# A change to a kernel

A Trainium2 kernel in Tile. Each change is traced through the code before it is run; then its result is given, and at the end why.

## The inputs

From the reference program:

~~~python
D_MODEL = 1024
BATCH = 1
SEQ = 256
DEPTH = 2
N_EVEN = (DEPTH + 1) // 2
N_ODD = DEPTH // 2
POOL_WINDOWS = (2, 4, 8, 16)
POOL_GROUPS = 4
POOL_WIDTH = D_MODEL // 2
POOL_GDIM = POOL_WIDTH // POOL_GROUPS
SGU_GROUPS = 4
SGU_WIDTH = D_MODEL // 2
SGU_GDIM = SGU_WIDTH // SGU_GROUPS
SGU_CHUNK = 128
EVEN_IN = POOL_WIDTH + 2 * SGU_WIDTH
EVEN_MIX = POOL_WIDTH + SGU_WIDTH
NSA_HEADS = 8
NSA_KV_GROUPS = 2
NSA_HPG = NSA_HEADS // NSA_KV_GROUPS
NSA_HEAD_DIM = 64
NSA_WIDTH = NSA_HEADS * NSA_HEAD_DIM
NSA_KV_WIDTH = NSA_KV_GROUPS * NSA_HEAD_DIM
CMP_BLOCK = 32
CMP_STRIDE = 16
CMP_HIDDEN = 128
SEL_BLOCK = 64
SEL_TOPK = 16
WINDOW = 512
Q_BLOCK = 128
FORCE_SCORE = 1.0e4
ROPE_THETA = 500000.0
ROPE_DIM = NSA_HEAD_DIM // 4
RET_HEADS = 4
RET_HEAD_DIM = 128
RET_WIDTH = RET_HEADS * RET_HEAD_DIM
RET_CHUNK = 128
RET_THETA = 10000.0
ODD_IN = NSA_WIDTH + 6 * NSA_KV_WIDTH + 3 * NSA_HEADS + 4 * RET_WIDTH
ODD_MIX = NSA_WIDTH + RET_WIDTH
NEG_INF = -1.0e30
N_MOD = 9
def setup_inputs(seed=0):
    out = dict(first_inputs(seed))
    for name, value in second_inputs(seed + 1).items():
        if name != "x":
            out[name + "_2"] = value
    return out
def setup_inputs(seed=0):
    import zlib
    import numpy as np
    out = dict(_drawn_inputs(seed))
    spreads = {}
    factors = {'ev_sgu_ln_g': 2.706,
     'ev_sgu_ln_b': 6.956,
     'od_cmp_k_pos': 8.0,
     'norm_g_2': 4.208,
     'da_subln_2': 8.0,
     'ga_q_norm_2': 8.0,
     'ga_k_norm_2': 8.0}
    for name, (base, spread) in spreads.items():
        noise = np.random.default_rng([zlib.crc32(name.encode()), seed]).standard_normal(out[name].shape)
        drawn = base * np.exp(spread * noise) if base else spread * noise
        out[name] = __import__('jax').numpy.asarray(drawn.astype(out[name].dtype))
    for name, factor in factors.items():
        out[name] = (out[name] * factor).astype(out[name].dtype)
    return out
~~~

## The kernel

This version passes the check below. Parts that the changes do not touch are left out, as marked.

~~~python
import math
from contextlib import contextmanager
import numpy as np
import concourse.bass as bass
import concourse.tile as tile
from concourse import mybir
F32 = mybir.dt.float32
F32R = mybir.dt.float32r
I32 = mybir.dt.int32
AF = mybir.ActivationFunctionType
ALU = mybir.AluOpType
AX = mybir.AxisListType
PSUM = bass.MemoryType.PSUM
P = 128
D = 1024
KD = D // P
T = 256
F = 2816
NF = F // P
# ... lines 20 to 44 stand in the diff
        nc, wp = self.nc, self.wp
        raw = wp.tile([P, 1024], F32, name="raw", tag="raw", bufs=RAW)
        nc.sync.dma_start(raw, src)
        hi = wp.tile([P, 1024], F32R, name="whi", tag="hi", bufs=RING)
        lo = wp.tile([P, 1024], F32R, name="wlo", tag="lo", bufs=RING)
        nc.scalar.copy(hi, raw)
        nc.vector.tensor_sub(lo, raw, hi.bitcast(F32))
        return (hi.rearrange("p (a b) -> p a b", a=a), lo.rearrange("p (a b) -> p a b", a=a))
    def mm3(self, out, lh, ll, rh, rl, first, last):
        mm = self.nc.tensor.matmul
        mm(out, lh, rh, start=first, stop=False)
        mm(out, lh, rl, start=False, stop=False)
        mm(out, ll, rh, start=False, stop=last)
# ... lines 58 to 64 left out
        nc.vector.tensor_scalar(m, ss, scale, eps, op0=ALU.mult, op1=ALU.add)
# ... lines 66 to 68 left out
    def square_sum(self, x, weight=1.0):
# ... lines 70 to 80 left out
    def residual(self, y, tt, g, eps, weight=1.0):
        nc = self.nc
        x = self.x[tt]
        ss = self.square_sum(y, weight)
        yg = []
        for n in range(2):
            t = self.t("bt", name="yg")
            nc.vector.tensor_tensor(t, y[n], g[:, n * 512:n * 512 + 512], op=ALU.mult)
            yg.append(t)
        r = self.power(ss, eps / weight ** 2)
        for n in range(2):
            h = slice(n * 512, n * 512 + 512)
            nc.vector.scalar_tensor_tensor(x[:, h], yg[n], r, x[:, h], op0=ALU.mult, op1=ALU.add)
    def rms(self, tt):
        nc = self.nc
# ... lines 96 to 148 stand in the diff
        res = []
        for k in range(KD):
            ps = self.t(tag, name="tps")[:, :n]
            for tt in range(ntt):
                nc.tensor.transpose(ps[:, tt * P:tt * P + P], src(tt, k), self.ident)
            t = self.t(out, dt=F32R, name="yhl")
            hi, lo = t[:, :n], t[:, n:]
            nc.scalar.copy(hi, ps)
            nc.vector.tensor_sub(lo, ps, hi.bitcast(F32))
            res.append((hi, lo))
        return res
# ... lines 160 to 162 left out
        nc.scalar.activation(t, g, AF.Tanh, scale=0.5)
# ... lines 164 to 168 left out
    def parts(self, tag, h, n):
        nc = self.nc
        hh = self.t(tag, dt=F32R, name="hh")[:, :n]
        nc.scalar.copy(hh, h)
# ... lines 173 to 179 stand in the diff
            hh, hl = parts
            for tt in tts:
                for n in range(2):
# ... lines 183 to 223 stand in the diff
                w = self.weight(down(0, f // 2), 2)
# ... lines 225 to 249 stand in the diff
    def project_steps(self, xt, tts, w, n, ps, tail=0):
        wts = []
        def part(kp, i, kk):
            k = 2 * kp + kk
            s = slice(tts[i] * P, tts[i] * P + P)
            wt = wts[kp]
            self.mm3(ps[i][:, :n], xt[k][0][:, s], xt[k][1][:, s], wt[0][:, kk, :n], wt[1][:, kk, :n], k == 0, k == KD - 1)
        m, q = len(tts), KD // 2
        for kp in range(q - tail):
# ... lines 259 to 263 left out
        for kp in range(q - tail, q):
# ... lines 265 to 271 left out
    def project_streams(self, xt, w, ps):
        wts = [None] * 4
        for s in range(2):
            banks = ps(s)
            for kp in range(KD // 2):
                if s == 0:
                    wts[kp] = self.weight(w(kp), 2)
                for kk in range(2):
                    k = 2 * kp + kk
                    for i in range(2):
                        c = slice((2 * s + i) * P, (2 * s + i) * P + P)
# ... lines 283 to 292 stand in the diff
        for tt in range(4):
            self.x.append(cp.tile([P, D], F32, name=f"x{tt}"))
        for tt in range(2):
            nc.sync.dma_start(self.x[tt], a["x"][tt])
        self.ident = cp.tile([P, P], F32, name="ident")
# ... lines 298 to 304 left out
    def col(self, base):
        return lambda k: self.cols[:, base + k:base + k + 1]
# ... lines 307 to 323 left out
        for tt in range(2):
# ... lines 325 to 337 left out
    def ada_setup(self):
        nc, cp = self.nc, self.cp
# ... lines 340 to 346 stand in the diff
        self.ada_done = 0
    def ada(self, n):
        nc = self.nc
        for _ in range(n):
# ... lines 351 to 365 left out
    def modulation(self, l, k, s):
        assert self.ada_done >= (l * 9 + k + 2) * KD
        return (lambda kk: self.mcol[:, l, k + 1, s, kk:kk + 1], lambda kk: self.mcol[:, l, k, s, kk:kk + 1])
    def gates(self, l, k, streams, tag):
        nc = self.nc
        assert self.ada_done >= (l * 9 + k + 3) * KD
        b = C_NORMG + (l * 6 + 2 * (k // 3) + 1) * 8
        out = []
# ... lines 374 to 380 stand in the diff
                                        gc[:, 4 * h:4 * h + 4].unsqueeze(2).to_broadcast([P, 4, P]), op=ALU.mult)
                ps = self.t(tag, name="gps")
                nc.tensor.matmul(ps, self.ones, d.rearrange("p a b -> p (a b)"), start=True, stop=True)
                nc.scalar.copy(g[:, h * 512:h * 512 + 512], ps)
            out.append(g)
        return out
    def gelu2(self, out, x, n):
# ... lines 388 to 392 left out
        nc.scalar.activation(s, s, AF.Tanh, scale=math.sqrt(2 / math.pi))
# ... lines 394 to 404 stand in the diff
        for tt in range(2):
            v = self.t("av", name="v")
            self.gelu2(v, pv[tt], 512)
            bs = self.st(6)
# ... lines 409 to 427 left out
        sb = self.t("cst", (1, 512), name="sgu_b")
        nc.sync.dma_start(sb, a["sgu_b"])
        av = []
        for tt in range(2):
            t = self.t("av", name="a")
            nc.scalar.copy(t, pa[tt])
            av.append(t)
# ... lines 435 to 441 stand in the diff
            d = self.t("df", (P, T), name="diff")
# ... lines 443 to 449 stand in the diff
            nc.scalar.activation(t[:, :T], ps2, AF.Copy, scale=sc)
            nc.vector.scalar_tensor_tensor(t[:, T:], ps2, sc, t[:, :T].bitcast(F32), op0=ALU.mult, op1=ALU.subtract)
# ... lines 452 to 458 stand in the diff
            u = self.t("u", (P, T))
            self.gelu2(u, ps, T)
            ut.append(u)
            d = pool(c)
            if c:
                yt.append(pool_out(c - 1, last))
            last = d
# ... lines 466 to 472 stand in the diff
                nc.tensor.matmul(o, self.ones[:1], sb[:, gs], start=False, stop=True)
            y = self.t("df", (P, T), name="yb")
# ... lines 475 to 478 left out
            yt.append((t[:, :T], t[:, T:]))
# ... lines 480 to 487 stand in the diff
        x1, x2 = xv[:, :, :half], xv[:, :, half:2 * half]
# ... lines 489 to 496 left out
        nc.vector.tensor_tensor(x1, x1, t[1], op=ALU.subtract)
# ... lines 498 to 507 stand in the diff
                t = self.t("L", name="z" + name)[:, :n]
                nc.scalar.activation(t, ps[tt][:, :n], AF.Copy, scale=scale)
                z[name].append(t)
        def chunk(*args):
# ... lines 512 to 518 stand in the diff
        mask = self.t("msk", (P, T), name="mask")
# ... lines 520 to 529 left out
        for tt in range(2):
# ... lines 531 to 533 left out
        for tt in range(2):
            self.rope_half(z["q"][tt], 8, 64, 8, 64, tt)
        chunk(2, "wg", 280)
        for tt in range(2):
# ... lines 538 to 541 left out
        kt = [[self.t("L", (P, 2, T), name="kt") for _ in range(2)] for _ in range(2)]
# ... lines 543 to 547 left out
        qt = []
# ... lines 549 to 562 left out
        def compress(i):
# ... lines 564 to 576 left out
            blk = self.t("A", (P, 16, 2, 15), name="blk")
            for g in range(2):
                base = src[g]
# ... lines 580 to 593 stand in the diff
                    nc.scalar.activation(kct[r, par].rearrange("p g n -> p (g n)"), ps[r], AF.Copy, scale=0.5)
            else:
                for g in range(2):
# ... lines 597 to 603 stand in the diff
        def ret_steps():
# ... lines 605 to 620 left out
        for _ in range(2):
# ... lines 622 to 628 left out
        yc = [self.t("L", name="yc") for _ in range(2)]
        state = {}
        def scores_cmp(t):
# ... lines 632 to 648 left out
            pc = self.t("A", (P, 8, 32), name="pc")
            nc.gpsimd.memset(pc, 0.0)
            nc.vector.tensor_tensor(pc[:, :, :15], scp, cf.unsqueeze(2).to_broadcast([P, 8, 15]), op=ALU.mult)
# ... lines 652 to 658 stand in the diff
            nc.scalar.copy(pct, ps)
            state["pct", t] = pct
            state["o", t] = self.t("o", (P, 8, 64))
        def scores(t, h):
            nk = t + 1
            ts = slice(t * P, t * P + P)
            gate = z["wg"][t][:, 256:280].rearrange("p (h c) -> p h c", c=3)
# ... lines 666 to 679 left out
            state[t, h] = pt
# ... lines 681 to 687 stand in the diff
            pT = self.t("A", (P, 2, T), name="pT")
            if h % 2:
                nc.vector.tensor_copy(pT[:, :, :nk * P], tps[:, :, :nk * P])
# ... lines 691 to 711 left out
        for _ in ret:
# ... lines 713 to 716 left out
        yd = [self.t("L", name="yd") for _ in range(2)]
        sr = []
        for h in range(4):
# ... lines 720 to 726 left out
            s = self.t("A", name="rs")[:, :384]
            dc = decay[h // 2][:, h % 2]
            nc.vector.tensor_tensor(s[:, :T], ps[:, :T], dc, op=ALU.mult)
# ... lines 730 to 736 stand in the diff
                s = sr[h]
                if tt == 0:
                    nc.tensor.matmul(po[:, h], s[:, :P], z["rv"][0][:, hs], start=True, stop=True)
# ... lines 740 to 742 left out
            for h in range(4):
                bs = self.st(6)
                nc.vector.bn_stats(bs, po[:, h])
                nc.vector.bn_aggr(mv[:, 2 * h:2 * h + 2], bs)
            r = self.rstd(mv.rearrange("p (h c) -> p c h", c=2)[:, 1], 4, 1.0, 1e-5)
# ... lines 748 to 756 stand in the diff
        nc.tensor.matmul(ps, q, k, start=True, stop=True)
        nm, s = self.st(1), self.st(1)
        nc.vector.tensor_reduce(nm, ps, axis=AX.X, op=ALU.max, negate=True)
        p = self.t("A", name="p")[:, :nk]
        nc.scalar.activation(p, ps, AF.Exp, bias=nm, accum_out=s)
        return p, s
# ... lines 763 to 769 stand in the diff
        nc.scalar.copy(pT[:, :n], tps[:, :n])
        for j, kt in enumerate(kts):
            nc.tensor.matmul(o, pT[:, j], v(kt), start=j == 0, stop=j == n - 1)
    def da_mixer(self):
# ... lines 774 to 787 stand in the diff
# ... lines 788 to 791 left out
        nlam = self.t("nlam", (P, 1))
        nc.vector.tensor_tensor(nlam, le[:, 1:2], le[:, 0:1], op=ALU.subtract)
        nc.vector.tensor_single_scalar(nlam, nlam, 0.2, op=ALU.subtract)
        sub = self.t("sub", (P, 1))
        nc.sync.dma_start(sub, a["subln"])
# ... lines 797 to 803 stand in the diff
            z = self.t("rz", (P, T), name="z")
            zs = self.t("rz", (P, T), name="zs")
            scale = 0.125 if which == 0 else 1.0
# ... lines 807 to 823 left out
        po, s0s, probs, ys, yt = {}, {}, {}, {}, []
        def keys(qt):
            return (0, 1, 2, 3) if qt < 2 else (2, 3)
        def att_scores(h, qt):
# ... lines 828 to 834 left out
            nc.vector.scalar_tensor_tensor(c1, c1, s0, nlam, op0=ALU.mult, op1=ALU.mult)
            nc.vector.tensor_copy(s0s[h][:, qt:qt + 1], s0)
            nc.vector.scalar_tensor_tensor(p0, p1, c1, p0, op0=ALU.mult, op1=ALU.add)
# ... lines 838 to 852 stand in the diff
# ... lines 853 to 857 left out
# ... lines 858 to 864 stand in the diff
            nc.scalar.activation(hi, ps, AF.Copy, scale=sub)
            nc.vector.scalar_tensor_tensor(lo, ps, sub, hi.bitcast(F32), op0=ALU.mult, op1=ALU.subtract)
            yt.append((hi, lo))
# ... lines 868 to 870 left out
        for n in range(len(seq) + 1):
# ... lines 872 to 876 left out
            if n >= 1:
                h, qt = seq[n - 1]
                att_values(h, qt)
                if qt == 3:
                    finish(h)
# ... lines 882 to 890 stand in the diff
        sv = src.rearrange("p (h w) -> p h w", w=w)
# ... lines 892 to 894 left out
        sb = cs[:, 1].rearrange("p (m two) -> p m two", two=2)
# ... lines 896 to 902 left out
    def ga_mixer(self):
        nc, a = self.nc, self.a
        cs = self.t("cs", (P, 2, 2, P))
# ... lines 906 to 912 stand in the diff
            nc.scalar.copy(z, ps)
            zv = z.rearrange("p (h d) -> p h d", d=P)
            sq = self.t("z", name="sq")[:, :w]
# ... lines 916 to 926 left out
# ... lines 927 to 933 stand in the diff
                v.append(t)
            src = [heads(ps[i][:, :T], 2, 2 * s + i, 1) for i in range(2)]
# ... lines 936 to 952 stand in the diff
                nc.vector.tensor_copy(t, tp)
                qT.append(t)
            yield
        for _ in query_steps(0):
# ... lines 957 to 959 left out
        po, sm, probs = {}, {}, {}
        def att_scores(hb, hh, qt):
            probs[hb, hh, qt], s = self.scores(qT[hb * 4 + hh][:, qt * P:qt * P + P], kt[hb], 512)
            if hh == 0:
                sm[hb, qt] = self.st(4)
# ... lines 965 to 971 stand in the diff
        seq = [(hb, hh, qt) for hb in range(2) for qt in range(2) for hh in range(4)]
        for n in range(len(seq) + 1):
            if n < len(seq):
                att_scores(*seq[n])
            if n < 6:
# ... lines 977 to 986 stand in the diff
            for tt in range(out.shape[0]):
                self.nc.sync.dma_start(out[tt], self.x[tt])
            return True
# ... lines 990 to 1022 stand in the diff
            for i in range(2):
                k = 6 * i
                n = 1 if l == 1 and i == 1 else 2
                if n == 2:
# ... lines 1027 to 1053 stand in the diff
    Program(tc, a, stop).run()
# ... lines 1055 to 1092 left out
        lo = np.maximum(t + 1 - w, 0)
# ... lines 1094 to 1106 left out
    tt = np.arange(T).reshape(2, P).T[:, :, None]
# ... lines 1108 to 1119 left out
    qk = w[:, :2048].reshape(D, 16, P)[:, :, perm].reshape(D, 2048)
# ... lines 1121 to 1152 left out
~~~

## The check

Each version is built for the chip and then run in the instruction-level simulator with its race detector on. The run must end, and the outputs must be finite and agree with the reference within bounds. A version can fail by a data race, a semaphore race, a deadlock, NaN or inf, wrong values, a read of memory that it has not written, or a refusal by the build. The simulator fills memory that was never written with NaN and refuses most reads of bytes that still belong to an earlier tile. Tile gives a tile its slot at its first write; tiles of one tag take their slots in the order in which the code first writes them, while other ready work may be reordered; a deadlock over slots is found when the kernel is built.

## Change 1, to the kernel above

~~~diff
--- before.py
+++ after.py
@@ -20,25 +20,30 @@
 EPS = 1e-6
 BIG = 1.0e30
 RAW, RING, TAIL = 3, 5, 3
+BANKS = {"t": 2, "p": 2, "S": 3, "o": 1}
+SHARED = {"xt": 16, "full": 2, "xs": 3}
 NCOL = 32 + 4 + 144 + 96
 C_MIXPRE, C_FFNPRE, C_PSCALE, C_ADAB, C_NORMG = 0, 16, 32, 36, 180
 class Program:
     def __init__(self, tc, a, stop=None):
         self.tc, self.nc, self.a, self.stop = tc, tc.nc, a, stop
     @contextmanager
-    def phase(self, name, psum, sbuf):
-        tc = self.tc
-        self.bufs = {**psum, **sbuf}
-        with tc.tile_pool(name=name + "_p", bufs=1, space=PSUM, reuse_waits="tile") as pp, \
-                tc.tile_pool(name=name + "_s", bufs=1, reuse_waits="tile") as sp:
-            self.pp, self.sb, self.psum = pp, sp, psum
+    def phase(self, name, sbuf):
+        with self.tc.tile_pool(name=name, bufs=1, reuse_waits="tile") as self.sb:
+            self.bufs = sbuf
             yield
     def t(self, tag, shape=(P, 512), dt=F32, name=None):
         name = name or tag
-        if isinstance(self.bufs[tag], str):
-            tag = self.bufs[tag]
-        pool = self.pp if tag in self.psum else self.sb
-        return pool.tile(list(shape), dt, name=name, tag=tag, bufs=self.bufs[tag])
+        pool, bufs = self.sb, self.bufs
+        if tag in BANKS:
+            pool, bufs = self.pp, BANKS
+        elif tag in SHARED:
+            pool, bufs = self.cp, SHARED
+        elif isinstance(bufs[tag], str):
+            tag = bufs[tag]
+            if tag in SHARED:
+                pool, bufs = self.cp, SHARED
+        return pool.tile(list(shape), dt, name=name, tag=tag, bufs=bufs[tag])
     def st(self, n=1):
         return self.stp.tile([P, 8], F32, name="st", tag="st", bufs=40)[:, :n]
     def weight(self, src, a):
@@ -96,53 +101,85 @@
         x = self.x[tt]
         halves = [x[:, n * 512:n * 512 + 512] for n in range(2)]
         r = self.power(self.square_sum(halves), EPS)
-        t = self.cp.tile([P, D], F32, name="xs", tag="xs", bufs=3)
+        t = self.t("xs", (P, D))
         for n in range(2):
             nc.vector.tensor_scalar(t[:, n * 512:n * 512 + 512], halves[n], r, None, op0=ALU.mult)
         self.xs[tt] = t
-    def update(self, y, g, eps, weight=1.0, last=False):
-        for tt in range(len(y)):
-            self.residual(y[tt], tt, g[tt // 2], eps, weight)
-            if last:
-                self.nc.sync.dma_start(self.a["out"][tt], self.x[tt])
-            elif tt == 1:
-                for i in range(2):
-                    self.rms(i)
-    def norm_t(self, streams, tag):
-        nc = self.nc
-        two = len(streams) == 2
-        res = []
+    def streams_of(self, i):
+        l, k = divmod(i, 2)
+        if l < 2:
+            return [(self.col((C_FFNPRE if k else C_MIXPRE) + 8 * l), None)]
+        l, k = divmod(i - 4, 3)
+        return [self.modulation(l, 3 * k, s) for s in range(1 if i == 9 else 2)]
+    def next_norm(self):
+        self.at += 1
+        self.coming, self.fresh = [], True
         for _ in range(KD):
-            if two:
-                res.append((self.t("xt", dt=F32R, name="xh"), self.t("xt", dt=F32R, name="xl")))
+            if self.at >= 4 and self.at < 9:
+                self.coming.append((self.t("xt", dt=F32R, name="xh"), self.t("xt", dt=F32R, name="xl")))
             else:
                 t = self.t("xt", dt=F32R, name="xhl")
-                res.append((t[:, :T], t[:, T:]))
-        for si, (acol, bcol) in enumerate(streams):
-            sc = []
-            for tt in (2 * si, 2 * si + 1):
-                if tt not in self.xs:
-                    self.rms(tt)
-                sc.append(self.xs.pop(tt))
-            for k0 in range(0, KD, 2):
-                ps = self.t(tag, (P, 2, T), name="tps")
-                for k in range(2):
-                    for tt in range(2):
-                        nc.tensor.transpose(ps[:, k, tt * P:tt * P + P], sc[tt][:, (k0 + k) * P:(k0 + k + 1) * P], self.ident)
-                for k in range(2):
-                    kk = k0 + k
-                    hi, lo = res[kk]
-                    if two:
-                        hi, lo = hi[:, si * T:si * T + T], lo[:, si * T:si * T + T]
-                    if bcol is None:
-                        nc.scalar.activation(hi, ps[:, k], AF.Copy, scale=acol(kk))
-                        nc.vector.scalar_tensor_tensor(lo, ps[:, k], acol(kk), hi.bitcast(F32), op0=ALU.mult, op1=ALU.subtract)
-                    else:
-                        full = self.t("full", (P, T))
-                        nc.scalar.activation(full, ps[:, k], AF.Identity, scale=acol(kk), bias=bcol(kk))
-                        nc.vector.tensor_copy(hi, full)
-                        nc.vector.tensor_tensor(lo, full, hi.bitcast(F32), op=ALU.subtract)
-        return res
+                self.coming.append((t[:, :T], t[:, T:]))
+    def norm_t(self, si, tag="t"):
+        nc = self.nc
+        streams = self.streams_of(self.at)
+        acol, bcol = streams[si]
+        sc = []
+        for tt in (2 * si, 2 * si + 1):
+            if tt not in self.xs:
+                self.rms(tt)
+            sc.append(self.xs.pop(tt))
+        for k0 in range(0, KD, 2):
+            ps = self.t(tag, (P, 2, T), name="tps")
+            for k in range(2):
+                for tt in range(2):
+                    last = nc.tensor.transpose(ps[:, k, tt * P:tt * P + P], sc[tt][:, (k0 + k) * P:(k0 + k + 1) * P], self.ident)
+            for k in range(2):
+                kk = k0 + k
+                hi, lo = self.coming[kk]
+                if len(streams) == 2:
+                    hi, lo = hi[:, si * T:si * T + T], lo[:, si * T:si * T + T]
+                if bcol is None:
+                    nc.scalar.activation(hi, ps[:, k], AF.Copy, scale=acol(kk))
+                    nc.vector.scalar_tensor_tensor(lo, ps[:, k], acol(kk), hi.bitcast(F32), op0=ALU.mult, op1=ALU.subtract)
+                else:
+                    full = self.t("full", (P, T))
+                    nc.scalar.activation(full, ps[:, k], AF.Identity, scale=acol(kk), bias=bcol(kk))
+                    nc.vector.tensor_copy(hi, full)
+                    nc.vector.tensor_tensor(lo, full, hi.bitcast(F32), op=ALU.subtract)
+        return last
+    def take(self):
+        self.fresh = False
+        return self.coming
+    def update(self, part, n, y, g, eps, weight=1.0):
+        last = len(y) - 2
+        def parts(tt, r):
+            for i in r:
+                part(tt, i)
+        def res(tt):
+            self.residual(y[tt], tt, g[tt // 2], eps, weight)
+            if self.at == 9:
+                self.nc.sync.dma_start(self.a["out"][tt], self.x[tt])
+        def x_norm():
+            if self.at < 9:
+                self.rms(0)
+                self.rms(1)
+                if not self.fresh:
+                    self.next_norm()
+                return self.norm_t(0)
+        parts(0, range(n))
+        parts(1, range(n))
+        if last:
+            parts(2, range(n))
+        res(0)
+        res(1)
+        ins = x_norm()
+        if last:
+            parts(3, range(n // 2))
+            with self.tc.issue_after(ins.ins):
+                parts(3, range(n // 2, n))
+            res(2)
+            res(3)
     def split_t(self, src, ntt, tag, out):
         nc = self.nc
         n = ntt * P
@@ -173,7 +210,7 @@
         hl = self.t(tag, dt=F32R, name="hl")[:, :n]
         nc.vector.tensor_sub(hl, h, hh.bitcast(F32))
         return hh, hl
-    def ffn256(self, xt, gate, up, down, ada=0):
+    def ffn256(self, xt, gate, up, down, ada=0, after=None):
         acc = None
         held = []
         def lower(f, parts, w, tts):
@@ -183,41 +220,51 @@
                     s = slice(tt * P, tt * P + P)
                     self.mm3(acc[tt][n], hh[:, s], hl[:, s], w[0][:, n], w[1][:, n], f == 0, f == NF - 1)
         for f in range(NF):
-            ps = self.t("gu", (P, 2, T))
+            ps = self.t("tp"[f % 2], (P, 2, T), name="gu")
             for j, src in enumerate((gate(f), up(f))):
                 w = self.weight(src, 8)
                 for k in range(KD):
                     self.mm3(ps[:, j], w[0][:, k], w[1][:, k], xt[k][0], xt[k][1], k == 0, k == KD - 1)
             parts = self.parts("hp", self.hidden("tmp", ps[:, 0], ps[:, 1], T), T)
             if acc is None:
-                acc = [[self.t("acc", name="y") for _ in range(2)] for _ in range(2)]
+                acc = [[self.t(b, name="y") for b in bs] for bs in ("SS", "So")]
             if f in range(1, NF - TAIL + 1):
                 lower(*held.pop(0), range(2))
             held.append((f, parts, self.weight(down(f), 2)))
             self.ada(ada * (f + 1) // NF - ada * f // NF)
-        for tt in range(2):
-            for h in held:
-                lower(*h, (tt,))
-        return acc
-    def ffn512(self, xt, gate, up, down, ada=0):
+        if after:
+            after()
+        return lambda tt, i: lower(*held[i], (tt,)), TAIL, acc
+    def ffn512(self, xt, gate, up, down, ada=0, first=(0,), between=None):
         acc = None
         hid, prev, w = [], None, None
+        start = []
+        def upper(ps, wt, h):
+            for j in range(2):
+                for k in range(KD):
+                    self.mm3(ps[j][:, h], wt[j][0][:, k], wt[j][1][:, k], xt[k][0][:, h], xt[k][1][:, h], k == 0, k == KD - 1)
         def lower(f, parts, w):
             hh, hl = parts
             for tt in range(4):
                 s = slice(tt * P, tt * P + P)
                 self.mm3(acc[tt], hh[:, s], hl[:, s], w[0][:, f % 2], w[1][:, f % 2], f == 0, f == NF - 1)
+        def banks(f):
+            return [self.t("tp"[f % 2], name="gu") for _ in range(2)], [self.weight(src, 8) for src in (gate(f), up(f))]
+        for f in range(2):
+            start.append(banks(f))
+        for i, si in enumerate(first):
+            for b in start:
+                upper(*b, slice(si * T, si * T + T))
+            if i == 0:
+                between()
         for f in range(NF):
-            ps = [self.t("gu") for _ in range(2)]
-            wt = [self.weight(src, 8) for src in (gate(f), up(f))]
-            for h in ((slice(0, T), slice(T, 2 * T)) if f < 2 else (slice(0, 2 * T),)):
-                for j in range(2):
-                    for k in range(KD):
-                        self.mm3(ps[j][:, h], wt[j][0][:, k], wt[j][1][:, k], xt[k][0][:, h], xt[k][1][:, h], k == 0, k == KD - 1)
+            ps, wt = start[f] if f < 2 else banks(f)
+            if f >= 2:
+                upper(ps, wt, slice(0, 2 * T))
             hid.append(self.hidden("hid", ps[0], ps[1], 512))
             parts = self.parts("tmp", hid[-1], 512)
             if acc is None:
-                acc = [self.t("acc", name="y0") for _ in range(4)]
+                acc = [self.t(b, name="y0") for b in "SSSo"]
             if prev:
                 lower(*prev)
             if f % 2 == 0:
@@ -225,25 +272,24 @@
             prev = (f, parts, w)
             self.ada(ada // 2 * (f + 1) // NF - ada // 2 * f // NF)
         lower(*prev)
-        acc1 = [self.t("gu", name="y1") for _ in range(4)]
-        tail = NF - 8
+        acc1 = [self.t(b, name="y1") for b in "ttpp"]
+        tail = NF - 2 * TAIL
         held = []
+        def part(tt, i):
+            f, parts, w = held[i]
+            s = slice(tt * P, tt * P + P)
+            self.mm3(acc1[tt], parts[0][:, s], parts[1][:, s], w[0][:, f % 2], w[1][:, f % 2], f == 0, f == NF - 1)
         for f in range(NF):
             parts = self.parts("tmp" if f < tail else "hid", hid[f], 512)
             if f % 2 == 0:
                 w = self.weight(down(1, f // 2), 2)
+            held.append((f, parts, w))
             if f < tail:
                 for tt in range(4):
-                    s = slice(tt * P, tt * P + P)
-                    self.mm3(acc1[tt], parts[0][:, s], parts[1][:, s], w[0][:, f % 2], w[1][:, f % 2], f == 0, False)
+                    part(tt, 0)
+                held.pop()
                 self.ada(ada // 2 * (f + 1) // tail - ada // 2 * f // tail)
-            else:
-                held.append((f, parts, w))
-        for tt in range(4):
-            s = slice(tt * P, tt * P + P)
-            for f, parts, w in held:
-                self.mm3(acc1[tt], parts[0][:, s], parts[1][:, s], w[0][:, f % 2], w[1][:, f % 2], False, f == NF - 1)
-        return [[acc[tt], acc1[tt]] for tt in range(4)]
+        return part, 2 * TAIL, [[acc[tt], acc1[tt]] for tt in range(4)]
     def project(self, xt, tts, w, n, ps, tail=0):
         for _ in self.project_steps(xt, tts, w, n, ps, tail):
             pass
@@ -283,10 +329,22 @@
                         self.mm3(banks[i], xt[k][0][:, c], xt[k][1][:, c], wts[kp][0][:, kk], wts[kp][1][:, kk], k == 0, k == KD - 1)
             yield s, banks
     def out_proj(self, yt, w, banks):
-        ntt = len(banks[0])
-        for n in range(2):
-            self.project(yt, range(ntt), lambda kp: w(n, kp), 512, banks[n], tail=2 * n)
-        return [[banks[0][tt], banks[1][tt]] for tt in range(ntt)]
+        banks = [[self.t(b, name="yo") for b in bs] for bs in banks]
+        m, q = len(banks[0]), KD // 2
+        self.project(yt, range(m), lambda kp: w(0, kp), 512, banks[0])
+        wts = []
+        def part(tt, i):
+            kp = i + q - TAIL
+            for kk in range(2):
+                k = 2 * kp + kk
+                s = slice(tt * P, tt * P + P)
+                self.mm3(banks[1][tt], yt[k][0][:, s], yt[k][1][:, s], wts[kp][0][:, kk], wts[kp][1][:, kk], k == 0, k == KD - 1)
+        for kp in range(q):
+            wts.append(self.weight(w(1, kp), 2))
+            if kp < q - TAIL:
+                for tt in range(m):
+                    part(tt, kp - q + TAIL)
+        return part, TAIL, [[banks[0][tt], banks[1][tt]] for tt in range(m)]
     def setup(self):
         nc, a, cp = self.nc, self.a, self.cp
         self.x = []
@@ -340,7 +398,7 @@
         self.cond = cp.tile([P, 2, D], F32, name="cond")
         nc.sync.dma_start(self.cond, self.a["cond"].to_broadcast([P, 2 * D]).rearrange("p (s d) -> p s d", s=2))
         for s in range(2):
-            t = cp.tile([P, D], F32, name="ct", tag="xs", bufs=3)
+            t = self.t("xs", (P, D), name="ct")
             nc.scalar.activation(t, self.cond[:, s], AF.Tanh, scale=0.5)
             nc.vector.scalar_tensor_tensor(self.cond[:, s], t, 1.0, self.cond[:, s], op0=ALU.add, op1=ALU.mult)
         self.mcol = cp.tile([P, 2, 9, 2, KD], F32, name="mcol")
@@ -374,7 +432,7 @@
         for s in range(streams):
             gc = self.st(KD)
             nc.vector.tensor_tensor(gc, self.mcol[:, l, k + 2, s], self.cols[:, b:b + KD], op=ALU.mult)
-            g = self.cp.tile([P, D], F32, name="gate", tag="xs", bufs=3)
+            g = self.t("xs", (P, D), name="gate")
             for h in range(2):
                 d = self.t("diag", (P, 4, P))
                 nc.vector.tensor_tensor(d, self.ident.unsqueeze(1).to_broadcast([P, 4, P]),
@@ -394,11 +452,13 @@
         nc.vector.scalar_tensor_tensor(out, s, 1.0, x, op0=ALU.add, op1=ALU.mult)
     def even_mixer(self):
         nc, a = self.nc, self.a
-        xt = self.norm_t([(self.col(C_MIXPRE), None)], "gu")
+        self.next_norm()
+        self.norm_t(0)
+        xt = self.take()
         self.rope_tables()
-        pv = [self.t("acc", name="pv") for _ in range(2)]
+        pv = [self.t("p", name="pv") for _ in range(2)]
         self.project(xt, range(2), lambda kp: a["ev_w_in_x"][1, kp], 512, pv)
-        pa = [self.t("acc", name="pa") for _ in range(2)]
+        pa = [self.t("S", name="pa") for _ in range(2)]
         self.project(xt, range(2), lambda kp: a["ev_w_in_x"][0, kp], 512, pa)
         lng, lnb = self.bcast("row", "sgu_ln", 0, 512), self.bcast("row", "sgu_ln", 1, 512)
         vn = []
@@ -435,7 +495,7 @@
         ut = []
         def pool(g):
             gs = slice(g * P, g * P + P)
-            ps = self.t("gu", name="dps")[:, :T]
+            ps = self.t("t", name="dps")[:, :T]
             nc.tensor.matmul(ps[:, :P], av[0][:, gs], band[g][:, :P], start=True, stop=True)
             nc.tensor.matmul(ps[:, P:], av[0][:, gs], band[g][:, P:T], start=True, stop=False)
             nc.tensor.matmul(ps[:, P:], av[1][:, gs], band[g][:, T:T + P], start=False, stop=True)
@@ -443,7 +503,7 @@
             nc.vector.tensor_copy(d, ps)
             return d
         def pool_out(g, d):
-            ps2 = self.t("gu", name="yps")[:, :T]
+            ps2 = self.t("t", name="yps")[:, :T]
             nc.tensor.matmul(ps2, pw[:, g], d, start=True, stop=True)
             t = self.t("yt", dt=F32R, name="yhl")
             sc = self.cols[:, C_PSCALE + g:C_PSCALE + g + 1]
@@ -452,7 +512,7 @@
             return (t[:, :T], t[:, T:])
         yt = []
         for c in range(4):
-            ps = self.t("acc", name="ups")[:, :T]
+            ps = self.t("p", name="ups")[:, :T]
             w = self.weight(a["ev_w_in_u"][c], 8)
             for k in range(KD):
                 self.mm3(ps, w[0][:, k], w[1][:, k], xt[k][0], xt[k][1], k == 0, k == KD - 1)
@@ -466,7 +526,7 @@
         yt.append(pool_out(3, last))
         for g in range(4):
             gs = slice(g * P, g * P + P)
-            ps = self.t("gu", name="mps")[:, :T]
+            ps = self.t("t", name="mps")[:, :T]
             for tt in range(2):
                 o = ps[:, tt * P:tt * P + P]
                 nc.tensor.matmul(o, vn[tt][:, gs], ws[:, g], start=True, stop=False)
@@ -480,8 +540,7 @@
         self.ada_setup()
         for tt in range(2):
             nc.sync.dma_start(self.x[2 + tt], a["ctx"][tt])
-        banks = [[self.t("acc", name="yo") for _ in range(2)] for _ in range(2)]
-        return self.out_proj(yt, lambda n, kp: a["ev_w_out"][n, kp], banks)
+        return self.out_proj(yt, lambda n, kp: a["ev_w_out"][n, kp], ("SS", "So"))
     def rope_half(self, x, heads, width, half, base, tt):
         nc = self.nc
         xv = x.rearrange("p (h w) -> p h w", w=width)
@@ -498,10 +557,10 @@
         nc.vector.tensor_tensor(x2, t[2], t[0], op=ALU.add)
     def odd_mixer(self):
         nc, a = self.nc, self.a
-        xt = self.norm_t([(self.col(C_MIXPRE + 8), None)], "tp")
+        xt = self.take()
         z = {}
         def chunk_steps(i, name, n, scale=1.0):
-            ps = [self.t("pr", name="zps") for _ in range(2)]
+            ps = [self.t("p", name="zps") for _ in range(2)]
             yield from self.project_steps(xt, range(2), lambda kp: a["od_w_in"][i, kp], n, ps)
             z[name] = []
             for tt in range(2):
@@ -512,7 +571,7 @@
             for _ in chunk_steps(*args):
                 pass
         def pair_t(src, gw):
-            ps = self.t("tp", name="tps")[:, :T]
+            ps = self.t("t", name="tps")[:, :T]
             for tt in range(2):
                 nc.tensor.transpose(ps[:, tt * P:tt * P + P], src[tt][:, gw], self.ident)
             return ps
@@ -580,14 +639,14 @@
                 v = bass.AP(tensor=base.tensor, offset=base.offset, ap=[list(base.ap[0]), [2, 16], [16, 15]])
                 nc.vector.tensor_tensor(blk[:, :, g], v, cpos[:, i].unsqueeze(2).to_broadcast([P, 16, 15]), op=ALU.add)
             yield
-            ps = self.t("tp", name="hps")[:, :30]
+            ps = self.t("t", name="hps")[:, :30]
             for j in range(16):
                 nc.tensor.matmul(ps, w1[j // 8][:, j % 8], blk[:, j].rearrange("p g n -> p (g n)"), start=j == 0, stop=j == 15)
             h = self.t("A", name="ch")[:, :30]
             self.gelu2(h, ps, 30)
             yield
             if i == 0:
-                ps = self.t("tp", name="kps")[:, :30]
+                ps = self.t("t", name="kps")[:, :30]
                 nc.tensor.matmul(ps, cw2[:, 0], h, start=True, stop=True)
                 for par in range(2):
                     r = slice(64 * par, 64 * par + 64)
@@ -597,7 +656,7 @@
                     rep = self.t("A", (P, 4, 32), name="rep")
                     nc.vector.memset(rep, 0.0)
                     nc.vector.tensor_copy(rep[:, :, :15], h[:, g * 15:g * 15 + 15].unsqueeze(1).to_broadcast([P, 4, 15]))
-                    ps = self.t("tp", name="vps")[:, :64]
+                    ps = self.t("t", name="vps")[:, :64]
                     nc.tensor.matmul(ps, rep.rearrange("p m n -> p (m n)"), cw2[:, 1, :64], start=True, stop=True)
                     for m in range(4):
                         nc.scalar.activation(vbd[32 * m:32 * m + 32, g, m], ps[32 * m:32 * m + 32], AF.Copy, scale=0.5)
@@ -652,7 +711,7 @@
             state["pc", t] = pc
         def values_cmp(t):
             pc = state["pc", t]
-            ps = self.t("tp", (P, 2, P), name="tps")
+            ps = self.t("t", (P, 2, P), name="tps")
             for g in range(2):
                 nc.tensor.transpose(ps[:, g], pc[:, 4 * g:4 * g + 4].rearrange("p h n -> p (h n)"), self.ident)
             pct = self.t("pct", (P, 2, P))
@@ -681,7 +740,7 @@
         def values(t, h):
             nk, g = t + 1, h // 4
             pt, o, pct = state.pop((t, h)), state["o", t], state["pct", t]
-            tps = self.t("tp", (P, 2, T), name="tps")
+            tps = self.t("t", (P, 2, T), name="tps")
             for b in range(2):
                 for j in range(nk):
                     nc.tensor.transpose(tps[:, b, j * P:j * P + P], pt[:, b, j * P:j * P + P], self.ident)
@@ -730,7 +789,7 @@
             nc.vector.tensor_tensor(s[:, T:], ps[:, T:], dc[:, :P], op=ALU.mult)
             sr.append(s)
         for tt in range(2):
-            po = self.t("o", (P, 4, P), name="po")
+            po = self.t("o", (P, 4, P), name="o")
             mv = self.st(8)
             for h in range(4):
                 hs = slice(h * P, h * P + P)
@@ -748,9 +807,8 @@
             for h in range(4):
                 nc.vector.tensor_scalar(yd[tt][:, h * P:h * P + P], po[:, h], mv[:, 2 * h:2 * h + 1], r[:, h:h + 1], op0=ALU.subtract, op1=ALU.mult)
             nc.vector.tensor_tensor(yd[tt], yd[tt], z["rg"][tt], op=ALU.mult)
-        yt = self.split_t(lambda tt, k: (yc, yd)[k // 4][tt][:, k % 4 * P:k % 4 * P + P], 2, "tp", "xt")
-        banks = [[self.t(n, name="yo") for _ in range(2)] for n in ("pr", "S")]
-        return self.out_proj(yt, lambda n, kp: a["od_w_out"][n, kp], banks)
+        yt = self.split_t(lambda tt, k: (yc, yd)[k // 4][tt][:, k % 4 * P:k % 4 * P + P], 2, "t", "xt")
+        return self.out_proj(yt, lambda n, kp: a["od_w_out"][n, kp], ("pp", "SS"))
     def scores(self, q, k, nk):
         nc = self.nc
         ps = self.t("S", name="sps")[:, :nk]
@@ -763,7 +821,7 @@
     def values(self, o, p, v, kts):
         nc = self.nc
         n = len(kts)
-        tps = self.t("tp", (P, 4, P), name="tps")
+        tps = self.t("t", (P, 4, P), name="tps")
         for j in range(n):
             nc.tensor.transpose(tps[:, j], p[:, j * P:j * P + P], self.ident)
         pT = self.t("A", (P, 4, P), name="pT")
@@ -774,14 +832,16 @@
         nc, a = self.nc, self.a
         cs = self.t("cs", (P, 2, T))
         nc.sync.dma_start(cs, a["da_rope"])
-        xt = self.norm_t([self.modulation(0, 3, s) for s in range(2)], "tp")
+        xt = self.take()
         v = [[None, None] for _ in range(4)]
         for c in range(2):
-            for s, ps in self.project_streams(xt, lambda kp: a["da_w_v"][c, kp], lambda s: [self.t(("pr", "S")[s], name="vps") for _ in range(2)]):
+            for s, ps in self.project_streams(xt, lambda kp: a["da_w_v"][c, kp], lambda s: [self.t("Sp"[s], name="vps") for _ in range(2)]):
                 for i in range(2):
                     t = self.t("v")
                     nc.scalar.copy(t, ps[i])
                     v[2 * s + i][c] = t
+                if c == 0 and s == 0:
+                    self.norm_t(1)
         lam = self.bcast("lam", "lam", 0, 256).rearrange("p (i j d) -> p i j d", i=2, j=2)
         lp = self.t("lam", (P, 2, 64), name="lp")
         nc.vector.tensor_tensor(lp, lam[:, :, 0], lam[:, :, 1], op=ALU.mult)
@@ -797,7 +857,7 @@
         nc.vector.tensor_single_scalar(sub, sub, 0.8, op=ALU.mult)
         qs, ks = {}, {}
         def project(h, which):
-            ps = self.t("pr", name="qps")
+            ps = self.t("p", name="qps")
             w = self.weight(a["da_w_qk"][which, h], 8)
             for k in range(KD):
                 self.mm3(ps, w[0][:, k], w[1][:, k], xt[k][0], xt[k][1], k == 0, k == KD - 1)
@@ -838,15 +898,15 @@
             probs[h, qt] = p0
         def att_values(h, qt):
             if qt == 0:
-                po[h] = self.t("po", (P, 4, P))
+                po[h] = self.t("o", (P, 4, P))
             self.values(po[h][:, qt], probs.pop((h, qt)), lambda kt: v[kt][h // 4][:, h % 4 * P:h % 4 * P + P], keys(qt))
         def finish(h):
-            o = self.cp.tile([P, 4, P], F32, name="o", tag="xs", bufs=3)
+            o = self.t("xs", (P, 4, P), name="o")
             nc.scalar.copy(o, po.pop(h))
             e = self.st(4)
             nc.vector.tensor_tensor(e, s0s[h], s0s[h], op=ALU.mult)
             nc.vector.tensor_single_scalar(e, e, EPS, op=ALU.mult)
-            sq = self.cp.tile([P, 4, P], F32, name="sq", tag="xs", bufs=3)
+            sq = self.t("xs", (P, 4, P), name="sq")
             nc.gpsimd.tensor_tensor(sq, o, o, op=ALU.mult)
             ss = self.st(4)
             nc.vector.tensor_reduce(ss, sq, axis=AX.X, op=ALU.add)
@@ -858,7 +918,7 @@
             ys[h] = o
         def transpose(h):
             o = ys.pop(h)
-            ps = self.t("tp", name="tps")
+            ps = self.t("t", name="tps")
             for tt in range(4):
                 nc.tensor.transpose(ps[:, tt * P:tt * P + P], o[:, tt], self.ident)
             hi, lo = self.t("yt", dt=F32R, name="yh"), self.t("yt", dt=F32R, name="yl")
@@ -882,9 +942,8 @@
                 if qt == 1 and h:
                     transpose(h - 1)
         transpose(7)
-        g = self.gates(0, 3, 2, "pr")
-        banks = [[self.t(n, name="yo") for n in tags] for tags in (("S", "S", "S", "po"), ("tp", "tp", "pr", "pr"))]
-        return self.out_proj(yt, lambda n, kp: a["da_w_out"][n, kp], banks), g
+        g = self.gates(0, 3, 2, "p")
+        return self.out_proj(yt, lambda n, kp: a["da_w_out"][n, kp], ("SSSo", "ttpp")), g
     def rope_pairs(self, out, src, cs, heads, w):
         nc = self.nc
         n = heads * w
@@ -906,7 +965,7 @@
         nc.sync.dma_start(cs, a["ga_rope"])
         qn = self.t("qn", (P, 2, P))
         nc.sync.dma_start(qn, a["qk_norm"].to_broadcast([P, 2 * P]).rearrange("p (a b) -> p a b", a=2))
-        xt = self.norm_t([self.modulation(1, 3, s) for s in range(2)], "tp")
+        xt = self.take()
         def heads(ps, n, tt, which):
             w = n * P
             z = self.t("z")[:, :w]
@@ -927,7 +986,7 @@
             self.rope_pairs(o, z, cs[:, tt], n, P)
             return o
         v, kt, qT = [], [], []
-        for s, ps in self.project_streams(xt, lambda kp: a["ga_w_in"][2, kp], lambda s: [self.t(("pr", "S")[s], name="kv") for _ in range(2)]):
+        for s, ps in self.project_streams(xt, lambda kp: a["ga_w_in"][2, kp], lambda s: [self.t("Sp"[s], name="kv") for _ in range(2)]):
             for i in range(2):
                 t = self.t("v", (P, T))
                 nc.scalar.copy(t, ps[i][:, T:])
@@ -936,17 +995,19 @@
             if s == 0:
                 kt = [self.t("kt") for _ in range(2)]
             for g in range(2):
-                tp = self.t("tp", name="tps")[:, :T]
+                tp = self.t("t", name="tps")[:, :T]
                 for i in range(2):
                     nc.tensor.transpose(tp[:, i * P:i * P + P], src[i][:, g * P:g * P + P], self.ident)
                 nc.vector.tensor_copy(kt[g][:, s * T:s * T + T], tp)
+            if s == 0:
+                self.norm_t(1)
         def query_steps(c):
-            ps = [self.t("pr", name="q") for _ in range(2)]
+            ps = [self.t("p", name="q") for _ in range(2)]
             yield from self.project_steps(xt, range(2), lambda kp: a["ga_w_in"][c, kp], 512, ps)
             src = [heads(ps[tt], 4, tt, 0) for tt in range(2)]
             yield
             for h in range(4):
-                tp = self.t("tp", name="tps")[:, :T]
+                tp = self.t("t", name="tps")[:, :T]
                 for tt in range(2):
                     nc.tensor.transpose(tp[:, tt * P:tt * P + P], src[tt][:, h * P:h * P + P], self.ident)
                 t = self.t("qt", (P, T))
@@ -965,7 +1026,7 @@
             nc.vector.reciprocal(sm[hb, qt][:, hh:hh + 1], s)
         def att_values(hb, hh, qt):
             if hh == 0:
-                po[hb, qt] = self.t("po", (P, 4, P))
+                po[hb, qt] = self.t("o", (P, 4, P))
             self.values(po[hb, qt][:, hh], probs.pop((hb, hh, qt)), lambda j: v[j][:, hb * P:hb * P + P], range(4))
             if hh == 3:
                 nc.vector.tensor_tensor(y[qt][hb].rearrange("p (h d) -> p h d", d=P), po[hb, qt], sm[hb, qt].unsqueeze(2).to_broadcast([P, 4, P]), op=ALU.mult)
@@ -977,10 +1038,9 @@
                 next(more, None)
             if n >= 1:
                 att_values(*seq[n - 1])
-        g = self.gates(1, 3, 1, "pr")
-        yt = self.split_t(lambda tt, k: y[tt][k // 4][:, k % 4 * P:k % 4 * P + P], 2, "tp", "yt")
-        banks = [[self.t(n, name="yo") for _ in range(2)] for n in ("S", "pr")]
-        return self.out_proj(yt, lambda n, kp: a["ga_w_out"][n, kp], banks), g
+        g = self.gates(1, 3, 1, "p")
+        yt = self.split_t(lambda tt, k: y[tt][k // 4][:, k % 4 * P:k % 4 * P + P], 2, "t", "yt")
+        return self.out_proj(yt, lambda n, kp: a["ga_w_out"][n, kp], ("SS", "pp")), g
     def dump(self, name):
         if name == self.stop:
             out = self.a["x4"] if "x4" in self.a else self.a["out"]
@@ -990,33 +1050,36 @@
         return False
     def run(self):
         tc = self.tc
-        with tc.tile_pool(name="const", bufs=1) as self.cp, tc.tile_pool(name="wts", bufs=1) as self.wp, tc.tile_pool(name="stat", bufs=1) as self.stp:
+        with tc.tile_pool(name="const", bufs=1) as self.cp, tc.tile_pool(name="wts", bufs=1) as self.wp, tc.tile_pool(name="stat", bufs=1) as self.stp, \
+                tc.tile_pool(name="banks", bufs=1, space=PSUM) as self.pp:
             if not self.first():
                 self.second()
     def first(self):
         nc, a = self.nc, self.a
-        self.xs = {}
+        self.xs, self.at, self.fresh = {}, -1, False
         self.setup()
         for l in range(2):
             if l == 0:
-                ph = self.phase("even", {"gu": 3, "acc": 4}, {"rope": 4, "xt": 8, "yt": 8, "cst": 7, "row": 2, "av": 4, "u": 4, "df": 3, "gl": 3, "bt": 4, "g": 1})
+                ph = self.phase("even", {"rope": 4, "yt": 8, "cst": 7, "row": 2, "av": 4, "u": 4, "df": 3, "gl": 3, "bt": 4, "g": 1})
             else:
-                ph = self.phase("odd", {"tp": 2, "S": 2, "o": 1, "pr": 2}, {"xt": 8, "L": 19, "A": 6, "rt": 4, "qk": 4, "gl": 1, "row": 1, "bt": 4, "g": 1,
+                ph = self.phase("odd", {"L": 19, "A": 6, "rt": 4, "qk": 4, "gl": 1, "row": 1, "bt": 4, "g": 1,
                                 "msk": 2, "cmsk": 2, "flag": 1, "kct": 1, "pct": 2})
             with ph:
                 y = self.odd_mixer() if l else self.even_mixer()
                 g = self.bcast("g", "mix_post", l, D)
-                self.update(y, [g], EPS)
+                self.update(*y, [g], EPS)
                 if self.dump(f"mix{l}"):
                     return True
-            with self.phase(f"ffn{l}", {"gu": 3, "acc": 4}, {"xt": 8, "tmp": 6, "hp": 10, "bt": 4, "g": 1, "aw": 2, "aj": 1}):
-                xt = self.norm_t([(self.col(C_FFNPRE + 8 * l), None)], "gu")
-                y = self.ffn256(xt, lambda f: a["w_gate"][l, f], lambda f: a["w_up"][l, f], lambda f: a["w_down"][l, f], 12)
+            with self.phase(f"ffn{l}", {"tmp": 6, "hp": 10, "bt": 4, "g": 1, "aw": 2, "aj": 1}):
+                y = self.ffn256(self.take(), lambda f: a["w_gate"][l, f], lambda f: a["w_up"][l, f], lambda f: a["w_down"][l, f], 12, self.context if l else None)
                 g = self.bcast("g", "ffn_post", l, D)
-                self.update(y, [g], 4 * EPS)
+                self.update(*y, [g], 4 * EPS)
                 if self.dump(f"ffn{l}"):
                     return True
         return False
+    def context(self):
+        self.next_norm()
+        self.norm_t(1)
     def second(self):
         nc, a = self.nc, self.a
         for l in range(2):
@@ -1027,27 +1090,29 @@
                     sb = {"hid": 22, "tmp": 10, "diag": "tmp", "bt": "tmp", "aw": 2, "aj": 1}
                 else:
                     sb = {"tmp": 6, "hp": 10, "diag": "tmp", "bt": 4}
-                with self.phase(f"b{l}f{i}", {"gu": 4, "acc": 4}, {"full": 3, "xt": 8 * n, **sb}):
-                    xt = self.norm_t([self.modulation(l, k, s) for s in range(n)], "gu")
-                    g = self.gates(l, k, n, "gu")
+                with self.phase(f"b{l}f{i}", sb):
                     up = (lambda f: a["f_in"][l, i, f], lambda f: a["f_in"][l, i, NF + f])
+                    g = []
                     if n == 2:
-                        y = self.ffn512(xt, *up, lambda h, f: a["f_out"][l, i, h, f], 24 if l else 48)
+                        def between():
+                            if self.at > 4:
+                                self.norm_t(1)
+                            g.extend(self.gates(l, k, 2, "S"))
+                        y = self.ffn512(self.take(), *up, lambda h, f: a["f_out"][l, i, h, f], 24 if l else 48, (1, 0) if self.at == 4 else (0, 1), between)
                     else:
-                        y = self.ffn256(xt, *up, lambda f: a["f_out1"][f])
-                    self.update(y, g, 4 * EPS, 0.5, n == 1)
+                        g.extend(self.gates(l, k, 1, "S"))
+                        y = self.ffn256(self.take(), *up, lambda f: a["f_out1"][f])
+                    self.update(*y, g, 4 * EPS, 0.5)
                     if self.dump(f"b{l}ffn{i}"):
                         return
                 if i == 0:
                     if l == 0:
-                        ph = self.phase("da", {"tp": 2, "S": 3, "pr": 2, "po": 1}, {"full": 2, "xt": 16, "yt": 16, "v": 8, "q": 2, "k": 4, "rz": 4, "A": 7,
-                                        "cs": 1, "lam": "rz", "nlam": 1, "sub": 1, "diag": "A", "bt": "A"})
+                        ph = self.phase("da", {"yt": 16, "v": 8, "q": 2, "k": 4, "rz": 4, "A": 7, "cs": 1, "lam": "rz", "nlam": 1, "sub": 1, "diag": "A", "bt": "A"})
                     else:
-                        ph = self.phase("ga", {"tp": 2, "S": 3, "pr": 2, "po": 1}, {"full": 3, "xt": 16, "yt": 8, "v": 4, "kt": 2, "qt": 8, "y": 4, "A": 7, "z": 8,
-                                        "cs": 1, "qn": 1, "diag": "A", "bt": "z"})
+                        ph = self.phase("ga", {"yt": 8, "v": 4, "kt": 2, "qt": 8, "y": 4, "A": 7, "z": 8, "cs": 1, "qn": 1, "diag": "A", "bt": "z"})
                     with ph:
                         y, g = (self.da_mixer, self.ga_mixer)[l]()
-                        self.update(y, g, EPS)
+                        self.update(*y, g, EPS)
                         if self.dump(f"b{l}mix"):
                             return
 def build(tc, a, stop=None):
~~~

### Trace

1. Hunks, in order.
 - `BANKS = {"t": 2, "p": 2, "S": 3, "o": 1}` and `SHARED = {"xt": 16, "full": 2, "xs": 3}`: PSUM becomes one pool `banks` for the whole program, and xt, full and xs move to the const pool.
 - `t()`: looks tags up in BANKS, SHARED, then the phase's map.
 - `norm_t`: handles one stream per call, with `tag="t"` as default. `next_norm` counts norms in `self.at`.
 - `update`: runs the tail matmuls through `part(tt, i)` and starts the next norm.
 - `ffn256`: gu on t/p, acc on "SS","So", an `after` hook.
 - `ffn512`: two started f's, `first`, `between`, acc "SSSo", acc1 "ttpp".
 - `out_proj`: takes strings of bank tags and returns a `part`.
 - Mixers: gu/tp/pr/acc/po renamed to t/p/S/o; `norm_t(1)` inside da and ga.
 - `run`/`second`: new phase maps, `between`, gates on "S".

2. PSUM total. 2 + 2 + 3 + 1 = 8 tiles of at most one bank: [P, 512] fp32 is 2 KiB, and (P, 2, T) and (P, 4, P) are also 512 fp32. The Trainium skill's page "PSUM — Partial Sum Buffer" gives 8 banks of 2 KiB per partition, so the pool fits exactly. No tag has a spare slot.

3. The counter `at`. It starts at -1. `even_mixer` makes it 0, and each `update` whose norm is not yet fresh adds one: ffn0 1, odd 2, ffn1 3. `context` in ffn1 makes it 4 and sets `fresh`, so that update does not call `next_norm` again. Then b0f0 runs at 4, da 5, b0f1 6, b1f0 7, ga 8, b1f1 9. `streams_of(6)` is divmod(2, 3) = (0, 2), so `modulation(0, 6, s)`, which matches k = 6*i. The numbering agrees with the phases.

4. Are the ada columns ready? ffn0 and ffn1 give 12 each, 24. `modulation(0, 0, s)` needs 16, and gates(0, 0) needs 24. b0f0 adds 48, reaching 72; at = 6 needs 64. b0f1 reaches 120, where at = 7 needs 88 and at = 8 needs 112. b1f0 reaches 144, and at = 9 needs 136. All asserts hold.

5. xs has 3 slots: can `update` of b0f0 starve? Two gates are live. `res(0)` and `res(1)` read g[0] only, because `g[tt // 2]` is g[0] for tt 0 and 1. Then `self.rms(0)` takes the third slot and `self.rms(1)` takes the one g[0] frees; g[1] stays until `res(3)`. `norm_t(0)` transposes both and frees them. No cycle arises.

6. xt has 16 slots. The odd mixer uses 8 for its norm and 8 for `split_t(..., "t", "xt")`. `context` then wants 16 for at = 4, after the last `upper` of ffn1 has been written, so ffn1's 8 can be released by earlier instructions. In b0f0 all 16 are last read in the first loop of `ffn512`, before `update` writes the next 16. This closes with program order.

7. `update` of b0f0 on PSUM: `acc1 = [self.t(b, name="y1") for b in "ttpp"]`. `parts(0..2)` finish, `res(0)` and `res(1)` read acc1[0] and acc1[1], which frees both t banks. `norm_t(0)` then takes t tiles four times, each freed by its evacuation. parts(3) accumulates in p and is queued behind the last transpose, which does not need p. No cycle is present here.

8. `ffn512` tail: tail = 22 - 6 = 16, so held keeps f = 16..21 with three weights in a ring of 5. For f < 16 `part(tt, 0)` runs on a one-element held and pops it. start is f == 0 and stop is f == 21, so each accumulation group is whole.

9. The start of `ffn512` in b0f0 (at = 4). `banks(0)` asks "tp"[0] = "t" twice; `banks(1)` asks "p" twice. first = (1, 0): `upper` with si = 1 writes columns 256:512 of four tiles. `between` skips its norm because `if self.at > 4` is false, and gates take S tiles, freed by `nc.scalar.copy(g[...], ps)`. Then si = 0 completes the four tiles. acc on "SSSo" is first written afterwards. This trip runs through.

10. The same start in b0f1 (at = 6), first = (0, 1). `upper(*b, slice(0, 256))` for f = 0 writes both t tiles, which occupy both slots of t; f = 1 occupies both p slots. At i == 0 `between()` now takes `self.norm_t(1)` with no tag, so `ps = self.t(tag, (P, 2, T), name="tps")` asks for a t tile. Which t slot can it get?

11. When are the two t tiles of start[0] released? Their accessors are the two `upper` passes and `self.hidden("hid", ps[0], ps[1], 512)` at f = 0 of the next loop. The second pass is `upper(*b, slice(T, 2T))`, which multiplies by `xt[k][0][:, h]` with h = 256:512. Those columns are written only by `norm_t(1)`: `hi, lo = hi[:, si * T:si * T + T], ...` with si = 1. The da update wrote only `norm_t(0)`. So the transposes of `norm_t(1)` need a t slot, the slot needs `hidden`, `hidden` needs the second `upper`, and that needs `norm_t(1)`.

12. Could another slot open it? BANKS gives t exactly 2, and tiles of tag t are first written in code order: both start[0] tiles are written by the si = 0 pass before `tps`. Reordering does not help either, since the tile cannot be released without its later accessors. The S tag has free slots at this point, but the call does not name it. The cycle holds on every schedule.

13. Remaining places, briefly. In `da_mixer` `norm_t(1)` runs with v projections on "Sp"; s = 0 uses S and its banks are copied out, and t is free, so it passes. In `ga_mixer` it runs after the kt transposes of s = 0, whose t tiles are evacuated by `nc.vector.tensor_copy`. `ffn256` in ffn1 calls `after()` once the last gu tile (f = 21, p) and the t tile of f = 20 have been read by `hidden`, so `context` gets t slots. b1f0 (at = 7) repeats the cycle of step 11.

14. SBUF totals cannot be formed because several shapes lie in left-out lines. b0f0 and b0f1 keep xt at 16 and drop full from 3 to 2.

15. Weighing: the only fault found is the slot cycle on PSUM tag t in b0f1, certain and independent of timing. Slot deadlocks are found when the kernel is built, before any simulated value. The forecast is a deadlock at the `norm_t(1)` call inside `between`.

Verdict before the run: it deadlocks (chance of passing: 3 in 100).

### Result

The version deadlocked.

~~~text
DeadlockException: Deadlock detected!
Tile whi_12866 (needed by I-12868, InstTensorCopy from kernel.py::55) is waiting for a slot of tag 'hi' of pool 'wts' (bufs=5); all of that tag's slots are held by whi_12490, whi_12496, whi_12504, whi_12510, whi_12824.
Tile raw_12960 (needed by I-12961, InstDMACopy from kernel.py::52) is waiting for a slot of tag 'raw' (without tag= or offset=, a tile's tag is its name) of pool 'wts' (bufs=3); all of that tag's slots are held by raw_12864, raw_12870, raw_12946.
Tile tps_12634 (needed by I-12635, InstMatmult from kernel.py::136) is waiting for a slot of tag 't' of pool 'banks' (bufs=2); all of that tag's slots are held by gu_12486, gu_12487.
Tile gate_12701 (needed by I-12706, InstTensorCopy from kernel.py::442) is waiting for a slot of tag 'xs' of pool 'const' (bufs=3); all of that tag's slots are held by gate_12688, xs_12619, xs_12631.
If the tiles on a line above must be live at the same time, raise bufs= for their tag or give some of them another tag.
  line 1214, in kernel: with tile.TileContext(nc) as tc:
~~~

## Trying a fix

Step 11 found it: `tps_12634` is the `norm_t(1)` tile that `between` requests, and `gu_12486` and `gu_12487` are start[0]'s two tiles, filling tag `t` (bufs=2). The `xs`, `hi` and `raw` lines follow from that wait. Step 13 notes the same cycle in b1f0.

~~~diff
--- before.py
+++ after.py
@@ -1097,5 +1097,5 @@
                         def between():
                             if self.at > 4:
-                                self.norm_t(1)
+                                self.norm_t(1, "S")
                             g.extend(self.gates(l, k, 2, "S"))
                         y = self.ffn512(self.take(), *up, lambda h, f: a["f_out"][l, i, h, f], 24 if l else 48, (1, 0) if self.at == 4 else (0, 1), between)
~~~

The four transpose tiles now rotate through `S`, whose earlier accumulators are freed by the preceding update and whose next ones, "SSSo", are written after `between`. The transposes then free `xs_12619` and `xs_12631` for the gates, and the four started weights fit the ring of 5. One call site serves b0f1 and b1f0. PSUM stays at eight banks. The ga phase and b1f1, not yet reached, are the main risk, with SBUF sizes in left-out lines. Chance of passing: 85 in 100.

The patched version passed the check.

The run confirms that the patched version builds and passes the check in the simulator; it was not run on a chip. The patch cures the fault: the transposes no longer need a slot from tiles that wait for them. The early start stays whole; the transposes merely share `S` with the gates' tiles and the later `"SSSo"`. No other printed call needs mending. Single hunks were not tested alone.

## Why change 1 failed

Tile frees a slot only after the last use of the tile in it, and it cannot reorder the first writes of one tag. A producer whose output an open tile still needs must therefore not wait for that tile's slot. The rule comes from Tile, the count from `BANKS`.

Before the change, `norm_t` handled both streams before `ffn512` asked for its first `gu` tile, so every transpose tile could be freed without that loop.

On a chip. The build stops while the instructions are being ordered, so no program exists and nothing reaches a chip.

The trace in hindsight. Steps 10 to 12 decided it, and they hold.

Step 7 is false where it says parts(3) "is queued behind the last transpose": `parts(3, range(n // 2))` stands before `issue_after`, so with n = 6 only i = 3 to 5 are tied to it. Step 1 is false where it says that `xs` moves to the const pool: the removed lines already took it from `self.cp` with `tag="xs", bufs=3`. Step 6 speaks of an `upper` of ffn1, but ffn1 runs `ffn256`, which has none; the last reads of its `xt` tiles are the gate and up `mm3` calls. None of this touches the finding.

The repetition in b1f0 was not reported by the failing build; the same call serves both phases. The patched version also settles for the checker that the wider reuse of `xt` and `full` builds. Step 14 formed no space total, since it rested on left-out shapes; the passing build shows that the tiles fit.

To carry over. When a change puts a producer after the first write of tiles whose last use needs its output, directly or through other tiles, check that the tiles the producer needs come from a tag whose slots those open tiles do not all hold. Look at default tag arguments too.
